# A change to a kernel

A Trainium2 kernel in Tile. Each change is traced through the code before it is run; then its result is given, and at the end why.

## The inputs

From the reference program:

~~~python
D_MODEL = 1024
BATCH = 1
SEQ = 1024
DEPTH = 1
N_HEADS = 16
N_KV_GROUPS = 2
HEADS_PER_GROUP = N_HEADS // N_KV_GROUPS
HEAD_DIM = 64
NSA_WIDTH = N_HEADS * HEAD_DIM
KV_WIDTH = N_KV_GROUPS * HEAD_DIM
CMP_BLOCK = 32
CMP_STRIDE = 16
CMP_HIDDEN = 256
SEL_BLOCK = 64
N_SELECT = 8
WINDOW = 512
Q_BLOCK = 128
CONV_WIDTH = D_MODEL
CONV_KERNEL = 31
REL_BUCKETS = 32
REL_MAX_DIST = 128
EPS = 1e-6
MASK_VALUE = -1e30
FORCE_SCORE = 1e6
IN_WIDTH = NSA_WIDTH + 6 * KV_WIDTH + 3 * N_HEADS + NSA_WIDTH + 3 * CONV_WIDTH + 2 * D_MODEL
kernel_name = "hybrid_conformer_conv_nsa_gated_block"
_first_inputs = setup_inputs
_narrow_inputs = setup_inputs
~~~

The reference program's inputs, by name, type and shape:

~~~text
x: float32 [1, 1024, 1024]
norm_in_g: float32 [1, 1024]
w_in: float32 [1, 1024, 7984]
pos_ck: float32 [1, 32, 64]
w_ck1: float32 [1, 2048, 256]
w_ck2: float32 [1, 256, 64]
pos_cv: float32 [1, 32, 64]
w_cv1: float32 [1, 2048, 256]
w_cv2: float32 [1, 256, 64]
rel_bias: float32 [32, 16]
conv_w: float32 [1, 31, 1024]
conv_b: float32 [1, 1024]
conv_ln_g: float32 [1, 1024]
conv_ln_b: float32 [1, 1024]
w_conv_proj: float32 [1, 1024, 1024]
w_nsa_proj: float32 [1, 1024, 1024]
w_out: float32 [1, 1024, 1024]
norm_f_g: float32 [1024]
~~~

## The kernel

This version passes the check below. Parts that the changes do not touch are left out, as marked.

~~~python
from contextlib import ExitStack
import concourse.bass as bass
import concourse.tile as tile
from concourse import mybir
from concourse.masks import make_identity
from concourse._compat import with_exitstack
F32 = mybir.dt.float32
F32R = mybir.dt.float32r
AF = mybir.ActivationFunctionType
ALU = mybir.AluOpType
AX = mybir.AxisListType
PSUM = bass.MemoryType.PSUM
DRAM = bass.MemoryType.DRAM
P = 128
S = 1024
D = 1024
KT = D // P
NB = S // P
HALF = 512
NH = 16
HG = 8
DK = 64
NC = 63
TAPS = 31
EPS = 1e-6
BIG = 1e30
FORCE = 1e6
GONE = -3e6
TINY = 2.0 ** -126
C_Q = 0
C_KC = 1024
C_VC = 1152
C_KS = 1280
C_VS = 1408
C_KW = 1536
C_VW = 1664
C_ZN = 1840
C_GA = 2864
C_GB = 3888
C_ZC = 4912
C_MG = 5936
K_EDGE = 0
K_ROW = 384
K_KEEP = 385
K_ADD = 449
K_COLS = 513
LOW = -1000000
@with_exitstack
def hybrid_block(ctx, tc, x, norm_in_g, w_in, pos_ck, w_ck1, w_ck2, pos_cv, w_cv1, w_cv2,
# ... lines 50 to 52 left out
    x, w_in, out = x[0], w_in[0], out[0]
    def f(ap):
        return ap.bitcast(F32)
    def sub_low(eng, low, full, high):
        eng.tensor_tensor(low, full, f(high), op=ALU.subtract)
    const = ctx.enter_context(tc.tile_pool(name="const", bufs=1))
    big = ctx.enter_context(tc.tile_pool(name="big", bufs=1))
    wp = ctx.enter_context(tc.tile_pool(name="wp", bufs=2))
    dram = ctx.enter_context(tc.tile_pool(name="dram", bufs=1, space=DRAM))
    ident = const.tile([P, P], F32, name="ident")
    make_identity(nc, ident)
    ones = const.tile([P, P], F32, name="ones")
    nc.vector.memset(ones, 1.0)
    cs = const.tile([P, K_COLS], F32, name="cs")
    gates = const.tile([P, NB, 48], F32, name="gates")
    vec = const.tile([P, KT, 40], F32, name="vec")
    V_G, V_CB, V_LG, V_LB, V_CW = 0, 1, 2, 3, 4
    kca = const.tile([P, 2, DK], F32R, name="kca")
    kcb = const.tile([P, 2, DK], F32R, name="kcb")
    vcm = const.tile([P, 2, 2, P], F32R, name="vcm")
    QD = dram.tile([2, D, S], F32, name="QD")
    KD = dram.tile([2, 2, P, S], F32, name="KD")
    VD = dram.tile([2, 2, S, 192], F32, name="VD")
    ZD = dram.tile([D, S], F32, name="ZD")
    YD = dram.tile([2, D, S], F32, name="YD")
    GD = dram.tile([2 * D, S], F32, name="GD")
    OD = dram.tile([2, D, S], F32, name="OD")
    MD = dram.tile([D, S], F32, name="MD")
    TD = dram.tile([NH, P, 384], F32, name="TD")
    KP = 4
    def load_w(src):
        raw = wp.tile([P, KP, P], F32, tag="raw", name="raw", bufs=3)
        nc.sync.dma_start(raw, src.rearrange("(k p) n -> p k n", p=P))
        return raw
    def split_w(src, kq):
        raw = load_w(src[kq * KP * P:(kq + 1) * KP * P, :])
        wh = wp.tile([P, KP, P], F32R, tag="wh", name="wh", bufs=3)
        wl = wp.tile([P, KP, P], F32R, tag="wl", name="wl", bufs=3)
        nc.scalar.activation(wh, raw, AF.Copy)
        sub_low(nc.gpsimd, wl, raw, wh)
        return wh, wl
    def mm_tile(src, acts, mk):
        pss = [mk(), mk()]
        for kq in range(KT // KP):
            wh, wl = split_w(src, kq)
            for hf in range(2):
                mh, ml = acts[0][hf], acts[1][hf]
                for k in range(KP):
                    kk = kq * KP + k
                    nc.tensor.matmul(pss[hf], wh[:, k, :], mh[:, kk, :], start=(kk == 0), stop=False)
                    nc.tensor.matmul(pss[hf], wh[:, k, :], ml[:, kk, :], start=False, stop=False)
                    nc.tensor.matmul(pss[hf], wl[:, k, :], mh[:, kk, :], start=False, stop=(kk == KT - 1))
        return pss
    def rsqrt_mean(pool, ss, n, w, tag):
        v = pool.tile([P, w], F32, tag=f"{tag}v", name=f"{tag}v")
        s = pool.tile([P, w], F32, tag=f"{tag}s", name=f"{tag}s")
        y = pool.tile([P, w], F32, tag=f"{tag}y", name=f"{tag}y")
        parts = ss if isinstance(ss, list) else [ss]
        pw = w // len(parts)
        for j, part in enumerate(parts):
# ... lines 113 to 120 left out
    def big_pair():
        return [[big.tile([P, KT, HALF], F32R, tag=f"b{part}{hf}", name="act") for hf in range(2)]
                for part in range(2)]
    hT = big_pair()
    with ExitStack() as c1:
        pp = c1.enter_context(tc.tile_pool(name="pp", bufs=8, space=PSUM))
        def bank():
            return pp.tile([P, HALF], F32, tag="mm", name="mm")
        with ExitStack() as c0:
            p0 = c0.enter_context(tc.tile_pool(name="p0", bufs=1))
            xts = []
            for t in range(NB):
                xt = p0.tile([P, D], F32, tag="xt", name="xt", bufs=8)
                (nc.sync if t % 2 == 0 else nc.scalar).dma_start(xt, x[t * P:(t + 1) * P])
                xts.append(xt)
            rows = p0.tile([P, D], F32, name="rows")
# ... lines 137 to 147 left out
            bk = p0.tile([32, 384], F32, name="bk")
            rb = p0.tile([32, NH], F32, name="rb")
# ... lines 150 to 153 left out
            tv = p0.tile([NH, 384], F32, name="tv")
# ... lines 155 to 157 left out
            for hf in range(2):
                ss = p0.tile([P, 4], F32, tag="ss", name="ss", bufs=2)
                for j in range(4):
                    sq = p0.tile([P, D], F32, tag="sq", name="sq", bufs=2)
# ... lines 162 to 173 left out
        pc = c1.enter_context(tc.tile_pool(name="pc", bufs=1, reuse_waits="tile"))
        st = c1.enter_context(tc.tile_pool(name="st", bufs=2, reuse_waits="tile"))
        cv = pc.tile([P, KT, S], F32, name="cv")
        csum = pc.tile([P, S], F32, name="csum")
# ... lines 178 to 197 left out
        def pump(n):
            while n > 0 and taps:
                try:
                    next(taps[0])
                    n -= 1
                except StopIteration:
                    taps.pop(0)
        def project(col, evac, n=6):
            for hf, ps in enumerate(mm_tile(w_in[:, col:col + P], hT, bank)):
                evac(hf, ps)
            pump(n)
        def glu_pair(c0):
            us = []
            for ct in (c0, c0 + 1):
                u = pc.tile([P, TAPS - 1 + S], F32, tag="u", name="u", bufs=3)
                nc.gpsimd.memset(u[:, 0:TAPS - 1], 0.0)
                sg = st.tile([P, S], F32, tag="sg", name="sg", bufs=2)
                def ev_b(hf, ps):
                    nc.scalar.activation(sg[:, hf * HALF:(hf + 1) * HALF], ps, AF.Sigmoid)
                def ev_a(hf, ps):
                    o = TAPS - 1 + hf * HALF
                    nc.vector.tensor_tensor(u[:, o:o + HALF], ps, sg[:, hf * HALF:(hf + 1) * HALF], op=ALU.mult)
# ... lines 220 to 224 left out
        with ExitStack() as c2:
            cp = c2.enter_context(tc.tile_pool(name="cp", bufs=1, reuse_waits="tile"))
            w2s = []
            hidT = []
            for br, (col, pos, w1, w2) in enumerate(((C_KC, pos_ck, w_ck1, w_ck2), (C_VC, pos_cv, w_cv1, w_cv2))):
                w2t = cp.tile([P, 2, DK], F32, tag="w2t", name="w2t", bufs=2)
                nc.sync.dma_start(w2t, w2[0].rearrange("(l p) n -> p l n", p=P))
                prow = cp.tile([P, P], F32, tag="prow", name="prow", bufs=2)
# ... lines 233 to 236 left out
                posT = cp.tile([P, 16], F32, tag="posT", name="posT", bufs=2)
                nc.vector.tensor_copy(posT, pt[:, 0:16])
                xg = [cp.tile([P, 512], F32, tag=f"xg{g}", name="xg") for g in range(2)]
                def ev_x(hf, ps, xg=xg):
                    for g in range(2):
                        for s in range(2):
                            src = ps[g * DK:(g + 1) * DK, :].rearrange("p (m s) -> p m s", s=2)[:, :, s]
                            nc.scalar.activation(xg[g][s * DK:(s + 1) * DK, hf * 256:(hf + 1) * 256], src, AF.Copy)
                project(col, ev_x)
                xp = cp.tile([P, 16, P], F32, tag="xp", name="xp")
# ... lines 247 to 255 left out
                for q in range(4):
                    w1t = cp.tile([P, 4, 256], F32, tag="w1t", name="w1t", bufs=2)
# ... lines 258 to 261 left out
                sgh = cp.tile([P, 256], F32, tag="sgh", name="sgh", bufs=2)
# ... lines 263 to 267 left out
                if br == 0:
                    w2d = cp.tile([P, 2, P], F32, name="w2d")
                    for e in range(2):
                        nc.vector.tensor_copy(w2d[:, :, e * DK:(e + 1) * DK], w2t)
                    ht = cp.tile([P, 2, P], F32, name="ht")
# ... lines 273 to 284 left out
                else:
                    nc.vector.memset(f(vcm), 0.0)
                    for g in range(2):
                        hv = cp.tile([P, 2, P], F32, tag="hv", name="hv", bufs=2)
                        nc.gpsimd.memset(hv, 0.0)
                        for e in range(2):
                            nc.vector.tensor_copy(
                                hv[:, :, e * DK:e * DK + NC],
                                tp[:, 0:256].rearrange("p (j c) -> p j c", j=2)[:, :, g * NC:(g + 1) * NC])
                        vp = bank()
                        for j in range(2):
                            nc.tensor.matmul(vp[:, 0:DK], hv[:, j, :], w2t[:, j, :], start=(j == 0), stop=(j == 1))
                        for e in range(2):
                            r = slice(e * DK, (e + 1) * DK)
                            h0 = e * DK
                            l0 = DK - h0
                            nc.scalar.activation(vcm[r, g, e, h0:h0 + DK], vp[r, 0:DK], AF.Copy)
                            sub_low(nc.vector, vcm[r, g, e, l0:l0 + DK], vp[r, 0:DK], vcm[r, g, e, h0:h0 + DK])
        def ev_k(br):
            def ev(hf, ps):
                kh = st.tile([P, HALF], F32R, tag="eh", name="eh", bufs=2)
                kl = st.tile([P, HALF], F32R, tag="el", name="el", bufs=2)
                nc.scalar.activation(kh, ps, AF.Copy)
                sub_low(nc.vector, kl, ps, kh)
                sl = slice(hf * HALF, (hf + 1) * HALF)
                nc.sync.dma_start(KD[br, 0, :, sl], f(kh))
                nc.sync.dma_start(KD[br, 1, :, sl], f(kl))
            return ev
# ... lines 313 to 315 left out
        with ExitStack() as c2:
            cp = c2.enter_context(tc.tile_pool(name="cpv", bufs=1, reuse_waits="tile"))
            NV = 304
            raw = cp.tile([P, KT, NV], F32, name="rawv")
            wvh = cp.tile([P, KT, NV], F32R, name="wvh")
            wvl = cp.tile([P, KT, NV], F32R, name="wvl")
# ... lines 322 to 325 left out
            for t in range(NB):
                ps = bank()
                tk = slice(t * P, (t + 1) * P)
                tq = slice(t % 4 * P, (t % 4 + 1) * P)
                for k in range(KT):
                    hh, hl = (hT[part][t // 4][:, k, tq] for part in range(2))
                    nc.tensor.matmul(ps[:, 0:NV], hh, wvh[:, k, :], start=(k == 0), stop=False)
                    nc.tensor.matmul(ps[:, 0:NV], hh, wvl[:, k, :], start=False, stop=False)
                    nc.tensor.matmul(ps[:, 0:NV], hl, wvh[:, k, :], start=False, stop=(k == KT - 1))
                nc.scalar.activation(gates[:, t, :], ps[:, 256:NV], AF.Sigmoid)
                vt = st.tile([P, 4, 192], F32R, tag="vt", name="vt", bufs=2)
                pv = ps[:, 0:256].rearrange("p (a d) -> p a d", a=4)
                nc.scalar.activation(vt[:, :, 0:DK], pv, AF.Copy)
                nc.scalar.activation(vt[:, :, 2 * DK:3 * DK], pv, AF.Copy)
                sub_low(nc.vector, vt[:, :, DK:2 * DK], pv, vt[:, :, 0:DK])
                for br in range(2):
                    for g in range(2):
                        nc.sync.dma_start(VD[g, br, tk, :], f(vt[:, 2 * br + g, :]))
                pump(2)
        glu_pair(4)
        for t in range(KT):
            if t == 4:
                glu_pair(6)
            def ev_q(hf, ps):
                qh = st.tile([P, HALF], F32R, tag="eh", name="eh", bufs=2)
                ql = st.tile([P, HALF], F32R, tag="el", name="el", bufs=2)
                nc.scalar.activation(qh, ps, AF.Copy, scale=-DK ** -0.5)
                nc.vector.scalar_tensor_tensor(ql, ps, -DK ** -0.5, f(qh), op0=ALU.mult, op1=ALU.subtract)
                sl = slice(hf * HALF, (hf + 1) * HALF)
                nc.sync.dma_start(QD[0, t * P:(t + 1) * P, sl], f(qh))
                nc.sync.dma_start(QD[1, t * P:(t + 1) * P, sl], f(ql))
            project(C_Q + t * P, ev_q)
        for t in range(KT):
            def ev_zn(hf, ps):
                zs = st.tile([P, HALF], F32, tag="zs", name="zs", bufs=2)
                nc.scalar.activation(zs, ps, AF.Sigmoid)
                nc.vector.tensor_tensor(zs, ps, zs, op=ALU.mult)
                nc.sync.dma_start(ZD[t * P:(t + 1) * P, hf * HALF:(hf + 1) * HALF], zs)
            project(C_ZN + t * P, ev_zn, 8)
        pump(10 ** 6)
        lnp = c1.enter_context(tc.tile_pool(name="lnp", bufs=1, reuse_waits="tile"))
        mu = lnp.tile([P, S], F32, name="mu")
        for hf in range(2):
# ... lines 369 to 372 left out
        vsum = lnp.tile([P, S], F32, name="vsum")
        for k in range(KT):
            nc.vector.tensor_tensor(cv[:, k, :], cv[:, k, :], mu, op=ALU.subtract)
            sq = lnp.tile([P, S], F32, tag="sq", name="sq", bufs=2) if k else vsum
# ... lines 377 to 380 left out
        for hf in range(2):
            nc.tensor.matmul(pvs[hf], ones, vsum[:, hf * HALF:(hf + 1) * HALF], start=True, stop=True)
        rs = rsqrt_mean(lnp, pvs, D, S, "l")
        for k in range(KT):
            sg = st.tile([P, S], F32, tag="sg", name="sg", bufs=2)
# ... lines 386 to 391 left out
        for t in range(KT):
            def ev_zc(hf, ps):
                sl = slice(hf * HALF, (hf + 1) * HALF)
                zs = st.tile([P, HALF], F32, tag="zs", name="zs", bufs=2)
                nc.scalar.activation(zs, ps, AF.Sigmoid)
                nc.vector.tensor_tensor(zs, ps, zs, op=ALU.mult)
                nc.vector.tensor_tensor(zs, zs, cv[:, t, sl], op=ALU.mult)
                yh = st.tile([P, HALF], F32R, tag="eh", name="eh", bufs=2)
                yl = st.tile([P, HALF], F32R, tag="el", name="el", bufs=2)
                nc.scalar.activation(yh, zs, AF.Copy)
                sub_low(nc.vector, yl, zs, yh)
                nc.sync.dma_start(YD[0, t * P:(t + 1) * P, sl], f(yh))
                nc.sync.dma_start(YD[1, t * P:(t + 1) * P, sl], f(yl))
            project(C_ZC + t * P, ev_zc)
    pf = ctx.enter_context(tc.tile_pool(name="pf", bufs=2, space=PSUM))
    def fbank():
        return pf.tile([P, HALF], F32, tag="f", name="fb")
    with ExitStack() as c3:
        psS = c3.enter_context(tc.tile_pool(name="psS", bufs=3, space=PSUM))
        psT = c3.enter_context(tc.tile_pool(name="psT", bufs=2, space=PSUM))
        psO = c3.enter_context(tc.tile_pool(name="psO", bufs=1, space=PSUM))
        gp = c3.enter_context(tc.tile_pool(name="gp", bufs=1, reuse_waits="tile"))
        ap = c3.enter_context(tc.tile_pool(name="ap", bufs=2, reuse_waits="tile"))
        sp = c3.enter_context(tc.tile_pool(name="sp", bufs=2, reuse_waits="tile"))
        def merge_gates():
            for j in range(2 * KT):
                for hf, ps in enumerate(mm_tile(w_in[:, C_MG + j * P:C_MG + (j + 1) * P], hT, fbank)):
                    sl = slice(hf * HALF, (hf + 1) * HALF)
                    mg = ap.tile([P, HALF], F32, tag="mg", name="mg", bufs=1)
                    nc.scalar.activation(mg, ps, AF.Copy)
                    nc.sync.dma_start(GD[j * P:(j + 1) * P, sl], mg)
                yield
        filler = merge_gates()
        def fill(n):
            with tc.high_priority(offset=LOW):
                for _ in range(n):
                    next(filler, None)
        for g in range(2):
            K = {}
            V = {}
            for br in range(2):
                ka = gp.tile([P, S], F32R, tag=f"ka{br}", name="ka")
                kb = gp.tile([P, S], F32R, tag=f"kb{br}", name="kb")
                for part in range(2):
                    src = KD[br, part, g * DK:(g + 1) * DK, :]
                    nc.sync.dma_start(f(ka[part * DK:(part + 1) * DK, :]), src)
                    nc.sync.dma_start(f(kb[(1 - part) * DK:(2 - part) * DK, :]), src)
                vt = gp.tile([P, NB, 192], F32R, tag=f"v{br}", name="v")
                nc.sync.dma_start(f(vt), VD[g, br].rearrange("(c p) n -> p c n", p=P))
                K[br] = (ka, kb)
                V[br] = vt
            bt = gp.tile([P, HG, 256], F32, tag="bt", name="bt")
            for h8 in range(HG):
                row = TD[g * HG + h8].rearrange("p n -> (p n)")
                nc.sync.dma_start(bt[:, h8, :], row[127:127 + P * 383].rearrange("(p n) -> p n", n=383)[:, 0:256])
            bc = gp.tile([P, HG, 72], F32, tag="bc", name="bc")
            nc.gpsimd.memset(bc[:, :, 0:56], 0.0)
            nc.gpsimd.tensor_copy(bc[:, :, 56:72], bt.rearrange("p h (e s) -> p h e s", s=16)[:, :, :, 15])
            def select(qp):
                q = sp.tile([P, HG, 256], F32R, tag="q", name="q", bufs=2)
                for part in range(2):
                    nc.sync.dma_start(
                        f(q[part * DK:(part + 1) * DK]),
                        QD[part, g * 512:(g + 1) * 512, qp * 256:(qp + 1) * 256].rearrange("(h d) n -> d h n", h=HG))
                pcs, masks = [], []
                for b in range(2):
                    i = 2 * qp + b
                    cn = 8 * i + 7
                    sc = psS.tile([P, HALF], F32, tag="s", name="sb").rearrange("p (h c) -> p h c", h=HG)
                    for h8 in range(HG):
                        lhs = q[:, h8, b * P:(b + 1) * P]
                        nc.tensor.matmul(sc[:, h8, :], lhs, kca[:, g, :], start=True, stop=False)
                        nc.tensor.matmul(sc[:, h8, :], lhs, kcb[:, g, :], start=False, stop=True)
                    lt = sp.tile([P, HG, DK], F32, tag="lt", name="lt", bufs=2)
                    pcm = sp.tile([P, HG, DK], F32, tag="pcm", name="pcm", bufs=2)
                    nc.gpsimd.memset(pcm, 0.0)
                    L = lt[:, :, 0:cn]
                    nc.vector.tensor_tensor(L, sc[:, :, 0:cn], bc[:, :, 65 - 8 * i:72], op=ALU.add)
                    mn = sp.tile([P, HG], F32, tag="mn", name="mn")
                    nc.vector.tensor_reduce(mn, L, axis=AX.X, op=ALU.min)
                    nc.vector.tensor_tensor(L, L, mn.unsqueeze(2).broadcast_to([P, HG, cn]), op=ALU.subtract)
                    nc.scalar.activation(L, L, AF.Exp, scale=-1.0)
                    sm = sp.tile([P, HG], F32, tag="sm", name="sm")
                    nc.vector.tensor_reduce(sm, L, axis=AX.X, op=ALU.add)
                    nc.vector.tensor_scalar(sm, sm, 1e-30, None, op0=ALU.max)
                    rc = sp.tile([P, HG], F32, tag="rc", name="rc")
# ... lines 478 to 480 left out
                    if i < 4:
                        rg = sp.tile([P, HG], F32, tag="rg", name="rg")
                        if i == 0:
                            nc.vector.scalar_tensor_tensor(rg, rc, cs[:, K_ROW:K_ROW + 1], gc,
                                                           op0=ALU.mult, op1=ALU.mult)
                        else:
                            nc.vector.tensor_tensor(rg, rc, gc, op=ALU.mult)
                        nc.vector.tensor_tensor(pcm[:, :, 0:cn], L, rg.unsqueeze(2).broadcast_to([P, HG, cn]), op=ALU.mult)
                    else:
                        nc.vector.tensor_tensor(L, L, rc.unsqueeze(2).broadcast_to([P, HG, cn]), op=ALU.mult)
                        nc.vector.scalar_tensor_tensor(L, L, TINY, L, op0=ALU.is_ge, op1=ALU.mult)
                        nc.gpsimd.tensor_tensor(pcm[:, :, 0:cn], L, gc.unsqueeze(2).broadcast_to([P, HG, cn]), op=ALU.mult)
                        ih = sp.tile([P, 68], F32, tag="ih", name="ih")
                        nc.gpsimd.memset(ih, 0.0)
                        nc.vector.tensor_reduce(ih[:, 1:1 + cn], L.rearrange("p h c -> p c h"), axis=AX.X, op=ALU.add)
                        im = sp.tile([P, 16], F32, tag="im", name="im")
                        nc.vector.tensor_reduce(im, ih[:, 1:65].rearrange("p (j w) -> p j w", w=4), axis=AX.X, op=ALU.add)
# ... lines 498 to 501 left out
                        m8 = sp.tile([P, 8], F32, tag="m8", name="m8")
                        nc.vector.max(m8, im)
                        rp = sp.tile([P, 16], F32, tag="rp", name="rp")
                        nc.vector.match_replace(rp, m8, im, GONE)
                        msk = sp.tile([P, 16], F32, tag="msk", name="msk", bufs=4)
                        nc.vector.tensor_scalar(msk, rp, 0.5 * (GONE - FORCE), BIG, op0=ALU.is_gt, op1=ALU.mult)
                    pcs.append(pcm)
                    masks.append(msk)
                pch, pcl = [], []
                for hp2 in range(2):
                    tp = psT.tile([P, HALF], F32, tag="t", name="tb")
                    for hq in range(2):
                        hp = 2 * hp2 + hq
                        for b in range(2):
                            nc.tensor.transpose(tp[:, (2 * hq + b) * P:(2 * hq + b + 1) * P],
                                                pcs[b][:, 2 * hp:2 * hp + 2, :].rearrange("p h c -> p (h c)"), ident)
                    th = sp.tile([P, HALF], F32R, tag="pch", name="pch", bufs=3)
                    tl = sp.tile([P, HALF], F32R, tag="pcl", name="pcl", bufs=3)
# ... lines 520 to 524 left out
            def scores(q, h8, b, qp, br, msk):
# ... lines 526 to 532 left out
                elif n == 640:
                    cuts = [384, 256]
                else:
                    cuts = [HALF, n - HALF]
                pt = ap.tile([P, S if br == 0 else 640], F32, tag=f"p{br}", name="p", bufs=3)
                ac = ap.tile([P, 4], F32, tag="ac", name="ac", bufs=8)
                lhs = q[:, h8, b * P:(b + 1) * P]
                pieces = []
                o = 0
                for w in cuts:
                    s = psS.tile([P, HALF], F32, tag="s", name="sb")
                    ks = slice(first * P + o, first * P + o + w)
                    nc.tensor.matmul(s[:, 0:w], lhs, ka[:, ks], start=True, stop=False)
                    nc.tensor.matmul(s[:, 0:w], lhs, kb[:, ks], start=False, stop=True)
                    fw = min(max(far - o, 0), w)
                    if fw:
# ... lines 549 to 555 left out
                    if fw < w:
                        if br == 0 and i >= 4:
                            cm = ap.tile([P, P], F32, tag="cm", name="cm", bufs=3)
# ... lines 559 to 576 left out
            def softmax(parts, h8, qp, br):
                sm = ap.tile([P, 2], F32, tag="smx", name="smx", bufs=4)
                rc = ap.tile([P, 2], F32, tag="rcx", name="rcx", bufs=4)
                for b, (pt, n, mn) in enumerate(parts):
                    nc.scalar.activation(pt[:, 0:n], pt[:, 0:n], AF.Exp, bias=mn, scale=-1.0, accum_out=sm[:, b:b + 1])
                nc.vector.tensor_scalar(sm, sm, 1e-30, None, op0=ALU.max)
                nc.vector.reciprocal(rc, sm)
                gcol = (1 + br) * NH + g * HG + h8
                for b, (pt, n, mn) in enumerate(parts):
                    nc.gpsimd.tensor_scalar(pt[:, 0:n], pt[:, 0:n], rc[:, b:b + 1],
                                            gates[:, 2 * qp + b, gcol:gcol + 1], op0=ALU.mult, op1=ALU.mult)
            def weigh(O, parts, e, qp, br, last):
                lo = [0 if br == 0 else max(0, 2 * qp + b - 4) for b in range(2)]
                units = []
                for c in range(lo[0], 2 * qp + 2):
                    bs = [b for b in range(2) if lo[b] <= c <= 2 * qp + b]
                    units.append((c, bs))
                units.sort(key=lambda u: len(u[1]))
                banks, cur, used = [], [], 0
                for u in units:
                    if used + len(u[1]) > 4:
                        banks.append(cur)
                        cur, used = [], 0
                    cur.append((u, used))
                    used += len(u[1])
                banks.append(cur)
                for bi, bk in enumerate(banks):
                    tp = psT.tile([P, HALF], F32, tag="t", name="tb")
                    w = 0
                    for (c, bs), o in bk:
                        for j, b in enumerate(bs):
                            k0 = (c - lo[b]) * P
                            nc.tensor.transpose(tp[:, (o + j) * P:(o + j + 1) * P], parts[b][0][:, k0:k0 + P], ident)
                        w = (o + len(bs)) * P
                    th = ap.tile([P, HALF], F32R, tag="th", name="th", bufs=2)
                    tl = ap.tile([P, HALF], F32R, tag="tl", name="tl", bufs=2)
                    nc.scalar.activation(th[:, 0:w], tp[:, 0:w], AF.Copy)
                    sub_low(nc.vector, tl[:, 0:w], tp[:, 0:w], th[:, 0:w])
                    for ui, ((c, bs), o) in enumerate(bk):
                        lhs = V[br][:, c, e * DK:e * DK + P]
                        dst = O[:, e * 256 + bs[0] * P:e * 256 + (bs[-1] + 1) * P]
                        sl = slice(o * P, (o + len(bs)) * P)
                        end = last and bi == len(banks) - 1 and ui == len(bk) - 1
                        nc.tensor.matmul(dst, lhs, th[:, sl], start=False, stop=False)
                        nc.tensor.matmul(dst, lhs, tl[:, sl], start=False, stop=end)
            def attend(qp, sel):
                q, masks, pch, pcl = sel
                for hp in range(HG // 2):
                    fr = slice(g * 512 + hp * P, g * 512 + (hp + 1) * P)
                    tk = slice(qp * 256, (qp + 1) * 256)
                    zt = ap.tile([P, 256], F32, tag="zt", name="zt", bufs=2)
                    nc.sync.dma_start(zt, ZD[fr, tk])
                    O = psO.tile([P, HALF], F32, tag="o", name="ob")
                    for e in range(2):
                        h8 = 2 * hp + e
                        parts = {}
                        for br in (1, 0):
                            parts[br] = [scores(q, h8, b, qp, br, masks[b]) for b in range(2)]
                            softmax(parts[br], h8, qp, br)
                        sl = slice((hp % 2) * 256, (hp % 2 + 1) * 256)
                        dst = O[:, e * 256:(e + 1) * 256]
                        nc.tensor.matmul(dst, vcm[:, g, e, :], pch[hp // 2][:, sl], start=True, stop=False)
                        nc.tensor.matmul(dst, vcm[:, g, e, :], pcl[hp // 2][:, sl], start=False, stop=False)
                        weigh(O, parts[1], e, qp, 1, False)
                        weigh(O, parts[0], e, qp, 0, True)
                    ot = ap.tile([P, 256], F32, tag="ot", name="ot", bufs=2)
                    lo, hi = slice(0, DK), slice(DK, P)
                    nc.scalar.activation(ot[lo], O[hi, 0:256], AF.Copy)
                    nc.scalar.activation(ot[hi], O[lo, 256:512], AF.Copy)
                    nc.vector.tensor_tensor(ot[lo], O[lo, 0:256], ot[lo], op=ALU.add)
                    nc.vector.tensor_tensor(ot[hi], O[hi, 256:512], ot[hi], op=ALU.add)
                    nc.gpsimd.tensor_tensor(ot, ot, zt, op=ALU.mult)
                    oh = ap.tile([P, 256], F32R, tag="oh", name="oh", bufs=2)
                    ol = ap.tile([P, 256], F32R, tag="ol", name="ol", bufs=2)
                    nc.scalar.activation(oh, ot, AF.Copy)
                    sub_low(nc.gpsimd, ol, ot, oh)
                    nc.sync.dma_start(OD[0, fr, tk], f(oh))
                    nc.sync.dma_start(OD[1, fr, tk], f(ol))
                    if hp % 2:
                        fill(1)
            order = [0, 1, 2, 3]
            sels = {order[0]: select(order[0])}
            for n, qp in enumerate(order):
                if n + 1 < len(order):
                    sels[order[n + 1]] = select(order[n + 1])
                attend(qp, sels.pop(qp))
        fill(10 ** 3)
    ctx.enter_context(tc.high_priority(offset=2 * LOW))
    def load_big(src):
        acts = big_pair()
        for part in range(2):
            for hf in range(2):
                for q in range(2):
                    nc.sync.dma_start(
                        f(acts[part][hf][:, 4 * q:4 * q + 4, :]),
                        src[part, q * HALF:(q + 1) * HALF, hf * HALF:(hf + 1) * HALF].rearrange("(k p) n -> p k n", p=P))
        return acts
    ep = ctx.enter_context(tc.tile_pool(name="ep", bufs=2, reuse_waits="tile"))
    pe = ctx.enter_context(tc.tile_pool(name="pe", bufs=6, space=PSUM, reuse_waits="tile"))
    def ebank():
        return pe.tile([P, HALF], F32, tag="e", name="eb")
    ya = load_big(YD)
    for t in range(KT):
        for hf, ps in enumerate(mm_tile(w_conv_proj[0][:, t * P:(t + 1) * P], ya, ebank)):
            sl = slice(hf * HALF, (hf + 1) * HALF)
            gt = ep.tile([P, HALF], F32, tag="gt", name="gt", bufs=2)
            nc.sync.dma_start(gt, GD[t * P:(t + 1) * P, sl])
            nc.scalar.activation(gt, gt, AF.Sigmoid)
            mt = ep.tile([P, HALF], F32, tag="mt", name="mt", bufs=2)
            nc.vector.tensor_tensor(mt, ps, gt, op=ALU.mult)
            nc.sync.dma_start(MD[t * P:(t + 1) * P, sl], mt)
    oa = load_big(OD)
    mgh = ep.tile([P, KT, S], F32R, name="mgh", bufs=1)
    mgl = ep.tile([P, KT, S], F32R, name="mgl", bufs=1)
    for t in range(KT):
        for hf, ps in enumerate(mm_tile(w_nsa_proj[0][:, t * P:(t + 1) * P], oa, ebank)):
            sl = slice(hf * HALF, (hf + 1) * HALF)
            gt = ep.tile([P, HALF], F32, tag="gt", name="gt", bufs=2)
            nc.sync.dma_start(gt, GD[D + t * P:D + (t + 1) * P, sl])
            nc.scalar.activation(gt, gt, AF.Sigmoid)
            mt = ep.tile([P, HALF], F32, tag="mt", name="mt", bufs=2)
            nc.sync.dma_start(mt, MD[t * P:(t + 1) * P, sl])
            nc.vector.tensor_tensor(gt, ps, gt, op=ALU.mult)
            nc.vector.tensor_tensor(gt, gt, mt, op=ALU.add)
            nc.scalar.activation(mgh[:, t, sl], gt, AF.Copy)
            sub_low(nc.vector, mgl[:, t, sl], gt, mgh[:, t, sl])
    gf = ep.tile([P, D], F32, name="gf", bufs=1)
    nc.sync.dma_start(gf, norm_f_g.unsqueeze(0).broadcast_to([P, D]))
    x0 = big.tile([P, NB, HALF], F32, tag="b01", name="x0")
    ss = ep.tile([P, NB, 2], F32, name="ss", bufs=1)
    for dh in range(2):
        tg = ep if dh == 0 else big
        woh = tg.tile([P, KT, HALF], F32R, tag="woh" if dh == 0 else "b00", name="woh", bufs=1)
        wol = tg.tile([P, KT, HALF], F32R, tag="wol" if dh == 0 else "b10", name="wol", bufs=1)
# ... lines 711 to 718 left out
        for t in range(NB):
            tk = slice(t * P, (t + 1) * P)
            ds_ = slice(dh * HALF, (dh + 1) * HALF)
            xt = ep.tile([P, HALF], F32, tag="gt", name="xr", bufs=2)
            nc.sync.dma_start(xt, x[tk, ds_])
            ps = ebank()
            for k in range(KT):
                nc.tensor.matmul(ps, mgh[:, k, tk], woh[:, k, :], start=(k == 0), stop=False)
                nc.tensor.matmul(ps, mgh[:, k, tk], wol[:, k, :], start=False, stop=False)
                nc.tensor.matmul(ps, mgl[:, k, tk], woh[:, k, :], start=False, stop=(k == KT - 1))
            sq = ep.tile([P, HALF], F32, tag="mt", name="sq", bufs=2)
            dst = x0[:, t, :] if dh == 0 else xt
            nc.vector.tensor_tensor(dst, ps, xt, op=ALU.add)
            nc.scalar.activation(sq, dst, AF.Square, accum_out=ss[:, t, dh:dh + 1])
            if dh:
                s1 = ep.tile([P, 1], F32, tag="s1", name="s1")
                nc.vector.tensor_tensor(s1, ss[:, t, 0:1], ss[:, t, 1:2], op=ALU.add)
                r = rsqrt_mean(ep, s1, D, 1, "f")
                ot = ep.tile([P, D], F32, tag="ot", name="ot", bufs=2)
# ... lines 738 to 763 left out
_INS = ["x", "norm_in_g", "w_in", "pos_ck", "w_ck1", "w_ck2", "pos_cv", "w_cv1", "w_cv2", "rel_bias", "conv_w",
        "conv_b", "conv_ln_g", "conv_ln_b", "w_conv_proj", "w_nsa_proj", "w_out", "norm_f_g"]
def kernel(**inputs):
# ... lines 767 to 775 left out
    for name, a in given.items():
        arrays[f"in_{name}_dram"] = a
        args.append(nc.dram_tensor(f"in_{name}_dram", a.shape, _mybir.dt.from_np(a.dtype), kind="ExternalInput").ap())
    args.append(nc.dram_tensor("out_0_dram", (1, S, D), F32, kind="ExternalOutput").ap())
# ... lines 780 to 784 left out
~~~

## The check

Each version is built for the chip and then run in the instruction-level simulator with its race detector on. The run must end, and the outputs must be finite and agree with the reference within bounds. A version can fail by a data race, a semaphore race, a deadlock, NaN or inf, wrong values, a read of memory that it has not written, or a refusal by the build. The simulator fills memory that was never written with NaN and refuses most reads of bytes that still belong to an earlier tile. Tile gives a tile its slot at its first write; tiles of one tag take their slots in the order in which the code first writes them, while other ready work may be reordered; a deadlock over slots is found when the kernel is built.

## Change 1, to the kernel above

~~~diff
--- before.py
+++ after.py
@@ -91,6 +91,17 @@
         nc.scalar.activation(wh, raw, AF.Copy)
         sub_low(nc.gpsimd, wl, raw, wh)
         return wh, wl
+    def mm_seq(src, acts, mk):
+        ws = [split_w(src, kq) for kq in range(KT // KP)]
+        for hf in range(2):
+            ps = mk()
+            mh, ml = acts[0][hf], acts[1][hf]
+            for kk in range(KT):
+                (wh, wl), k = ws[kk // KP], kk % KP
+                nc.tensor.matmul(ps, wh[:, k, :], mh[:, kk, :], start=(kk == 0), stop=False)
+                nc.tensor.matmul(ps, wh[:, k, :], ml[:, kk, :], start=False, stop=False)
+                nc.tensor.matmul(ps, wl[:, k, :], mh[:, kk, :], start=False, stop=(kk == KT - 1))
+            yield hf, ps
     def mm_tile(src, acts, mk):
         pss = [mk(), mk()]
         for kq in range(KT // KP):
@@ -403,21 +414,22 @@
                 nc.sync.dma_start(YD[0, t * P:(t + 1) * P, sl], f(yh))
                 nc.sync.dma_start(YD[1, t * P:(t + 1) * P, sl], f(yl))
             project(C_ZC + t * P, ev_zc)
-    pf = ctx.enter_context(tc.tile_pool(name="pf", bufs=2, space=PSUM))
+    pf = ctx.enter_context(tc.tile_pool(name="pf", bufs=1, space=PSUM))
+    ev = ctx.enter_context(tc.tile_pool(name="ev", bufs=2, reuse_waits="tile"))
     def fbank():
         return pf.tile([P, HALF], F32, tag="f", name="fb")
     with ExitStack() as c3:
         psS = c3.enter_context(tc.tile_pool(name="psS", bufs=3, space=PSUM))
-        psT = c3.enter_context(tc.tile_pool(name="psT", bufs=2, space=PSUM))
+        psT = c3.enter_context(tc.tile_pool(name="psT", bufs=3, space=PSUM))
         psO = c3.enter_context(tc.tile_pool(name="psO", bufs=1, space=PSUM))
         gp = c3.enter_context(tc.tile_pool(name="gp", bufs=1, reuse_waits="tile"))
         ap = c3.enter_context(tc.tile_pool(name="ap", bufs=2, reuse_waits="tile"))
         sp = c3.enter_context(tc.tile_pool(name="sp", bufs=2, reuse_waits="tile"))
         def merge_gates():
             for j in range(2 * KT):
-                for hf, ps in enumerate(mm_tile(w_in[:, C_MG + j * P:C_MG + (j + 1) * P], hT, fbank)):
+                for hf, ps in mm_seq(w_in[:, C_MG + j * P:C_MG + (j + 1) * P], hT, fbank):
                     sl = slice(hf * HALF, (hf + 1) * HALF)
-                    mg = ap.tile([P, HALF], F32, tag="mg", name="mg", bufs=1)
+                    mg = ev.tile([P, HALF], F32, tag="ev", name="mg")
                     nc.scalar.activation(mg, ps, AF.Copy)
                     nc.sync.dma_start(GD[j * P:(j + 1) * P, sl], mg)
                 yield
@@ -426,6 +438,7 @@
             with tc.high_priority(offset=LOW):
                 for _ in range(n):
                     next(filler, None)
+        fill(2 * KT)
         for g in range(2):
             K = {}
             V = {}
@@ -448,23 +461,26 @@
             nc.gpsimd.memset(bc[:, :, 0:56], 0.0)
             nc.gpsimd.tensor_copy(bc[:, :, 56:72], bt.rearrange("p h (e s) -> p h e s", s=16)[:, :, :, 15])
             def select(qp):
-                q = sp.tile([P, HG, 256], F32R, tag="q", name="q", bufs=2)
-                for part in range(2):
-                    nc.sync.dma_start(
-                        f(q[part * DK:(part + 1) * DK]),
-                        QD[part, g * 512:(g + 1) * 512, qp * 256:(qp + 1) * 256].rearrange("(h d) n -> d h n", h=HG))
+                q = []
+                for hp in range(HG // 2):
+                    qt = sp.tile([P, 2, 256], F32R, tag="q", name="q", bufs=6)
+                    for part in range(2):
+                        r0 = g * 512 + hp * P
+                        nc.sync.dma_start(
+                            f(qt[part * DK:(part + 1) * DK]),
+                            QD[part, r0:r0 + P, qp * 256:(qp + 1) * 256].rearrange("(h d) n -> d h n", h=2))
+                    q += [qt[:, 0, :], qt[:, 1, :]]
                 pcs, masks = [], []
                 for b in range(2):
                     i = 2 * qp + b
                     cn = 8 * i + 7
                     sc = psS.tile([P, HALF], F32, tag="s", name="sb").rearrange("p (h c) -> p h c", h=HG)
                     for h8 in range(HG):
-                        lhs = q[:, h8, b * P:(b + 1) * P]
+                        lhs = q[h8][:, b * P:(b + 1) * P]
                         nc.tensor.matmul(sc[:, h8, :], lhs, kca[:, g, :], start=True, stop=False)
                         nc.tensor.matmul(sc[:, h8, :], lhs, kcb[:, g, :], start=False, stop=True)
                     lt = sp.tile([P, HG, DK], F32, tag="lt", name="lt", bufs=2)
-                    pcm = sp.tile([P, HG, DK], F32, tag="pcm", name="pcm", bufs=2)
-                    nc.gpsimd.memset(pcm, 0.0)
+                    nc.gpsimd.memset(lt[:, :, cn:DK], 0.0)
                     L = lt[:, :, 0:cn]
                     nc.vector.tensor_tensor(L, sc[:, :, 0:cn], bc[:, :, 65 - 8 * i:72], op=ALU.add)
                     mn = sp.tile([P, HG], F32, tag="mn", name="mn")
@@ -485,14 +501,14 @@
                                                            op0=ALU.mult, op1=ALU.mult)
                         else:
                             nc.vector.tensor_tensor(rg, rc, gc, op=ALU.mult)
-                        nc.vector.tensor_tensor(pcm[:, :, 0:cn], L, rg.unsqueeze(2).broadcast_to([P, HG, cn]), op=ALU.mult)
+                        nc.vector.tensor_tensor(L, L, rg.unsqueeze(2).broadcast_to([P, HG, cn]), op=ALU.mult)
                     else:
                         nc.vector.tensor_tensor(L, L, rc.unsqueeze(2).broadcast_to([P, HG, cn]), op=ALU.mult)
                         nc.vector.scalar_tensor_tensor(L, L, TINY, L, op0=ALU.is_ge, op1=ALU.mult)
-                        nc.gpsimd.tensor_tensor(pcm[:, :, 0:cn], L, gc.unsqueeze(2).broadcast_to([P, HG, cn]), op=ALU.mult)
                         ih = sp.tile([P, 68], F32, tag="ih", name="ih")
                         nc.gpsimd.memset(ih, 0.0)
                         nc.vector.tensor_reduce(ih[:, 1:1 + cn], L.rearrange("p h c -> p c h"), axis=AX.X, op=ALU.add)
+                        nc.gpsimd.tensor_tensor(L, L, gc.unsqueeze(2).broadcast_to([P, HG, cn]), op=ALU.mult)
                         im = sp.tile([P, 16], F32, tag="im", name="im")
                         nc.vector.tensor_reduce(im, ih[:, 1:65].rearrange("p (j w) -> p j w", w=4), axis=AX.X, op=ALU.add)
                         nc.vector.tensor_tensor(im, im, ih[:, 0:64].rearrange("p (j w) -> p j w", w=4)[:, :, 0], op=ALU.add)
@@ -505,7 +521,7 @@
                         nc.vector.match_replace(rp, m8, im, GONE)
                         msk = sp.tile([P, 16], F32, tag="msk", name="msk", bufs=4)
                         nc.vector.tensor_scalar(msk, rp, 0.5 * (GONE - FORCE), BIG, op0=ALU.is_gt, op1=ALU.mult)
-                    pcs.append(pcm)
+                    pcs.append(lt)
                     masks.append(msk)
                 pch, pcl = [], []
                 for hp2 in range(2):
@@ -534,9 +550,9 @@
                     cuts = [384, 256]
                 else:
                     cuts = [HALF, n - HALF]
-                pt = ap.tile([P, S if br == 0 else 640], F32, tag=f"p{br}", name="p", bufs=3)
+                pt = ap.tile([P, S if br == 0 else 640], F32, tag=f"p{br}", name="p", bufs=4)
                 ac = ap.tile([P, 4], F32, tag="ac", name="ac", bufs=8)
-                lhs = q[:, h8, b * P:(b + 1) * P]
+                lhs = q[h8][:, b * P:(b + 1) * P]
                 pieces = []
                 o = 0
                 for w in cuts:
@@ -608,8 +624,8 @@
                             k0 = (c - lo[b]) * P
                             nc.tensor.transpose(tp[:, (o + j) * P:(o + j + 1) * P], parts[b][0][:, k0:k0 + P], ident)
                         w = (o + len(bs)) * P
-                    th = ap.tile([P, HALF], F32R, tag="th", name="th", bufs=2)
-                    tl = ap.tile([P, HALF], F32R, tag="tl", name="tl", bufs=2)
+                    th = ap.tile([P, HALF], F32R, tag="th", name="th", bufs=3)
+                    tl = ap.tile([P, HALF], F32R, tag="tl", name="tl", bufs=3)
                     nc.scalar.activation(th[:, 0:w], tp[:, 0:w], AF.Copy)
                     sub_low(nc.vector, tl[:, 0:w], tp[:, 0:w], th[:, 0:w])
                     for ui, ((c, bs), o) in enumerate(bk):
@@ -639,28 +655,25 @@
                         nc.tensor.matmul(dst, vcm[:, g, e, :], pcl[hp // 2][:, sl], start=False, stop=False)
                         weigh(O, parts[1], e, qp, 1, False)
                         weigh(O, parts[0], e, qp, 0, True)
-                    ot = ap.tile([P, 256], F32, tag="ot", name="ot", bufs=2)
+                    ot = ap.tile([P, 256], F32, tag="ot", name="ot", bufs=1)
                     lo, hi = slice(0, DK), slice(DK, P)
                     nc.scalar.activation(ot[lo], O[hi, 0:256], AF.Copy)
                     nc.scalar.activation(ot[hi], O[lo, 256:512], AF.Copy)
                     nc.vector.tensor_tensor(ot[lo], O[lo, 0:256], ot[lo], op=ALU.add)
                     nc.vector.tensor_tensor(ot[hi], O[hi, 256:512], ot[hi], op=ALU.add)
                     nc.gpsimd.tensor_tensor(ot, ot, zt, op=ALU.mult)
-                    oh = ap.tile([P, 256], F32R, tag="oh", name="oh", bufs=2)
-                    ol = ap.tile([P, 256], F32R, tag="ol", name="ol", bufs=2)
+                    oh = ap.tile([P, 256], F32R, tag="oh", name="oh", bufs=1)
+                    ol = ap.tile([P, 256], F32R, tag="ol", name="ol", bufs=1)
                     nc.scalar.activation(oh, ot, AF.Copy)
                     sub_low(nc.gpsimd, ol, ot, oh)
                     nc.sync.dma_start(OD[0, fr, tk], f(oh))
                     nc.sync.dma_start(OD[1, fr, tk], f(ol))
-                    if hp % 2:
-                        fill(1)
             order = [0, 1, 2, 3]
             sels = {order[0]: select(order[0])}
             for n, qp in enumerate(order):
                 if n + 1 < len(order):
                     sels[order[n + 1]] = select(order[n + 1])
                 attend(qp, sels.pop(qp))
-        fill(10 ** 3)
     ctx.enter_context(tc.high_priority(offset=2 * LOW))
     def load_big(src):
         acts = big_pair()
@@ -671,20 +684,20 @@
                         f(acts[part][hf][:, 4 * q:4 * q + 4, :]),
                         src[part, q * HALF:(q + 1) * HALF, hf * HALF:(hf + 1) * HALF].rearrange("(k p) n -> p k n", p=P))
         return acts
+    ya = load_big(YD)
+    for t in range(KT):
+        for hf, ps in mm_seq(w_conv_proj[0][:, t * P:(t + 1) * P], ya, fbank):
+            sl = slice(hf * HALF, (hf + 1) * HALF)
+            gt = ev.tile([P, HALF], F32, tag="ev", name="gt")
+            nc.sync.dma_start(gt, GD[t * P:(t + 1) * P, sl])
+            nc.scalar.activation(gt, gt, AF.Sigmoid)
+            mt = ev.tile([P, HALF], F32, tag="ev", name="mt")
+            nc.vector.tensor_tensor(mt, ps, gt, op=ALU.mult)
+            nc.sync.dma_start(MD[t * P:(t + 1) * P, sl], mt)
     ep = ctx.enter_context(tc.tile_pool(name="ep", bufs=2, reuse_waits="tile"))
-    pe = ctx.enter_context(tc.tile_pool(name="pe", bufs=6, space=PSUM, reuse_waits="tile"))
+    pe = ctx.enter_context(tc.tile_pool(name="pe", bufs=7, space=PSUM, reuse_waits="tile"))
     def ebank():
         return pe.tile([P, HALF], F32, tag="e", name="eb")
-    ya = load_big(YD)
-    for t in range(KT):
-        for hf, ps in enumerate(mm_tile(w_conv_proj[0][:, t * P:(t + 1) * P], ya, ebank)):
-            sl = slice(hf * HALF, (hf + 1) * HALF)
-            gt = ep.tile([P, HALF], F32, tag="gt", name="gt", bufs=2)
-            nc.sync.dma_start(gt, GD[t * P:(t + 1) * P, sl])
-            nc.scalar.activation(gt, gt, AF.Sigmoid)
-            mt = ep.tile([P, HALF], F32, tag="mt", name="mt", bufs=2)
-            nc.vector.tensor_tensor(mt, ps, gt, op=ALU.mult)
-            nc.sync.dma_start(MD[t * P:(t + 1) * P, sl], mt)
     oa = load_big(OD)
     mgh = ep.tile([P, KT, S], F32R, name="mgh", bufs=1)
     mgl = ep.tile([P, KT, S], F32R, name="mgl", bufs=1)
~~~

### Trace

1. The hunks, in order.
- `mm_seq`: new generator; loads both weight pieces (tags `raw`, `wh`, `wl`, 3 slots each), then one PSUM tile per half.
- `pf` 2 to 1 bank; new SBUF pool `ev`, 2 slots of [128, 512] fp32; `psT` 2 to 3 banks.
- `merge_gates` uses `mm_seq`; `mg` moves from `ap` to `ev`.
- `fill(2 * KT)` before the `g` loop.
- `q`: one [128, 8, 256] tile with 2 slots becomes four [128, 2, 256] tiles per `select`, tag `q`, 6 slots.
- `pcm` removed; `lt[:, :, cn:DK]` zeroed; products written in place into `L`; the gate product moves below the `ih` reduce; `pcs` holds `lt`.
- `p0`, `p1` 3 to 4 slots; `th`, `tl` 2 to 3; `ot`, `oh`, `ol` 2 to 1.
- `fill(1)` and `fill(10 ** 3)` removed.
- The conv projection moves above `ep`, using `mm_seq`, `fbank` and tag `ev`; `pe` 6 to 7 banks.

2. PSUM banks. Inside `c3`: `pf` 1 + `psS` 3 + `psT` 3 + `psO` 1 = 8. After `c3`: `pf` 1 + `pe` 7 = 8. Each tile is 512 fp32, one bank. Both sums fit the 8 banks.

3. `mm_seq` with one bank. `KT // KP` = 2, so two `wh` and two `wl` tiles are live out of 3 slots. Half 0: 24 matmuls, `start` at kk = 0, `stop` at kk = 7. The generator yields, so `nc.scalar.activation(mg, ps, AF.Copy)` is traced before the `mk()` of half 1. Half 1 waits only on that copy, and the copy needs an `ev` slot freed by an earlier store to `GD`. The next call's second `wh` waits on half 1 of this call, which needs nothing later. No cycle here. `fill(16)` runs j = 0 to 15; each `yield` follows the stores of its j, so all `GD` rows 0 to 2047 are written.

4. The in-place `L`. Is all of `lt` written before the transposes? i = 0: cn = 7, memset covers 7:64, the add covers 0:7. i = 7: cn = 63, memset covers 63:64. Full cover. For i ≥ 4 the `ih` reduce is traced before `nc.gpsimd.tensor_tensor(L, L, gc...)`, so it reads ungated values as before, and the write is ordered after that read. `lt` is SBUF, legal for GpSimd. Two `lt` tiles per `select`, 2 slots, freed by the transposes in the same `select`. Lines 478 to 480 are left out.

5. Addresses of `q`. g = 1, hp = 3: r0 = 512 + 384 = 896, rows 896 to 1023, heads 14 and 15; `q[6]`, `q[7]` match the old h8 = 6, 7. Values are unchanged.

6. Slots of `q`. Name tile A_k for `select(0)` and B_k for `select(1)`. Trace order: `select(0)`, `select(1)`, `attend(0)`. A0 to A3 take 4 slots, B0 and B1 take the last two. B2 needs the release of an A tile, B3 of a second. The last reader of A0 is `scores` in `attend(0)`, hp = 0, e = 1, through `lhs = q[h8][:, b * P:(b + 1) * P]`; that of A1 is in hp = 1. The old layout held 16 heads, two whole selects; the new one holds 12. So B2's load waits on work traced later. Can that work be moved ahead?

7. Tag `s` in `psS`. `select` allocates `sc = psS.tile([P, HALF], F32, tag="s", name="sb")`, and `scores` allocates `s = psS.tile([P, HALF], F32, tag="s", name="sb")`: one tag, 3 slots, first written in code order. The order is: S0 (select 0, b = 0), S1 (select 0, b = 1), S2 (select 1, b = 0), S3 (select 1, b = 1), S4 onward (`attend(0)`).
- S0, S1 read only A tiles, complete, and are released after the add into `L`.
- S2's first write is the matmul for h8 = 0, reading B0, which is loaded. It runs h8 = 0 to 3 on B0 and B1, then stalls at h8 = 4 on B2. It holds one slot.
- S3's first write also reads only B0 (`q[0][:, P:2P]`) and takes a freed slot. It stalls at h8 = 4 too.
- Two slots are held until B2 and B3 arrive. One slot remains for S4 onward.
First-write order alone does not block S4, so `attend(0)` has to run hp = 0 and hp = 1 scores on one slot.

8. Does one `s` slot suffice? Parts of `scores` are left out (lines 526 to 532, 549 to 555, 559 to 576). For qp = 0 the key span is at most 256 by `weigh`'s range c = 0 to 2qp + b, one piece or few. For qp = 1 onward the printed `cuts = [384, 256]` and `[HALF, n - HALF]` give two pieces. `pieces` may carry tiles past the `for w in cuts` loop; that is unseen. No certain stall follows from `s` alone.

9. The other tags on the path to freeing A0 and A1. A0 is last read in the scores of hp = 0, e = 1. The scores need `pt` slots: two per branch per head, 4 slots. Heads 0 and 1 fit without any `weigh`: A0 is released, and B2 can load. A1 needs heads 2 and 3, whose `pt` tiles need the release of those of heads 0 and 1. Their last readers are the transposes in `weigh`: `nc.tensor.transpose(tp[...], parts[b][0][:, k0:k0 + P], ident)`, the first writes of `tp = psT.tile([P, HALF], F32, tag="t", name="tb")`.

10. Tag `t` in `psT`. `select` allocates the same tag: `tp = psT.tile([P, HALF], F32, tag="t", name="tb")`, twice per call. Code order: T0, T1 (select 0), T2, T3 (select 1), T4 onward (`weigh` in `attend(0)`). T2's first write is the transpose of `pcs[0]`, the `lt` of select 1, b = 0. That needs `nc.vector.tensor_tensor(L, sc[:, :, 0:cn], ...)`, which reads all eight heads of S2, so it needs h8 = 6, 7 and therefore B3. T4 cannot be first written before T2 and T3, however many banks are free.

11. The chain. B3's load needs a second free `q` slot, from A1, A2, A3, B0, B1 or B2. B tiles are held until `attend(1)`. A1 needs the scores of head 2, whose `p1` tile is the fifth of that tag and needs a release. Each of the first four is released only by a `weigh` transpose into T4 or later. T4 follows T2; T2 needs S2 complete; S2 needs B3. A2 and A3 lie further behind in the same `p1` order. The cycle closes with no free link, and it uses printed lines only: g = 0, first trip.

12. The moved conv projection. `gt` and `mt` take both `ev` slots; `gt` is freed by the multiply, `mt` by its store, and the next half takes them in turn. `GD` rows are written in step 3, `YD` earlier. `load_big(YD)` reuses tags `b00` to `b11` after the last gate matmul reads `hT`. `ot`, `oh`, `ol` on one slot each are freed within their own hp. All closed.

13. SBUF per partition. `q` 16 to 12 KiB (−4), `pcm` −4, `mg` −2, `ev` +4, `p0` +4, `p1` +2.5, `th`/`tl` +4, `ot`/`oh`/`ol` −3: net +1.5 KiB in attention. The last phase carries +4 KiB for `ev`. Totals cannot be formed from the printed lines; a refusal for space stays possible only.

14. Weighing. The slot cycle of steps 6 to 11 holds on every schedule: `q` waits on `p1`, `p1` on tag `t`, tag `t` on `sc`, `sc` on `q`. A space refusal is merely possible. The forecast is a deadlock over slots found when the kernel is built.

Verdict before the run: it deadlocks (chance of passing: 7 in 100).

### Result

The version was refused by the build.

~~~text
ValueError: Not enough space for pool "ep" with 116.3125 kb per partition, max_allocated=0 in MemoryType.SB. There was 113.0625 kb per partition left
  Pool allocated at kernel.py:697
  line 794, in kernel: hybrid_block(tc, *args)
~~~

## Trying a fix

Pool "ep" needs 116.3125 kb per partition and 113.0625 remain: 3.25 short. The change opens `ev` in `ctx`; its two [128, 512] fp32 slots hold 4 kb until the kernel ends, though its last use precedes `ep`. Without them 117.0625 remain. An own stack, closed before `ep`, returns them and keeps both slots.
The refusal leaves steps 6 to 11 untested. Their cycle stands: two selects want eight `q` tiles, six slots exist, and B3's release lies behind tag `t`. More slots cost 2 kb each: the printed `gp`, `ap` and `sp` tiles already total about 112.6, so likely nothing fits. Tracing the next `select` after hp = 1 needs none: A0 and A1 are last read earlier, leaving A2, A3 and four B tiles.

~~~diff
--- before.py
+++ after.py
@@ -416,5 +416,6 @@
             project(C_ZC + t * P, ev_zc)
     pf = ctx.enter_context(tc.tile_pool(name="pf", bufs=1, space=PSUM))
-    ev = ctx.enter_context(tc.tile_pool(name="ev", bufs=2, reuse_waits="tile"))
+    c4 = ctx.enter_context(ExitStack())
+    ev = c4.enter_context(tc.tile_pool(name="ev", bufs=2, reuse_waits="tile"))
     def fbank():
         return pf.tile([P, HALF], F32, tag="f", name="fb")
@@ -669,9 +670,9 @@
                     nc.sync.dma_start(OD[0, fr, tk], f(oh))
                     nc.sync.dma_start(OD[1, fr, tk], f(ol))
+                    if hp == 1 and qp + 1 < len(order):
+                        sels[qp + 1] = select(qp + 1)
             order = [0, 1, 2, 3]
             sels = {order[0]: select(order[0])}
-            for n, qp in enumerate(order):
-                if n + 1 < len(order):
-                    sels[order[n + 1]] = select(order[n + 1])
+            for qp in order:
                 attend(qp, sels.pop(qp))
     ctx.enter_context(tc.high_priority(offset=2 * LOW))
@@ -695,4 +696,5 @@
             nc.vector.tensor_tensor(mt, ps, gt, op=ALU.mult)
             nc.sync.dma_start(MD[t * P:(t + 1) * P, sl], mt)
+    c4.close()
     ep = ctx.enter_context(tc.tile_pool(name="ep", bufs=2, reuse_waits="tile"))
     pe = ctx.enter_context(tc.tile_pool(name="pe", bufs=7, space=PSUM, reuse_waits="tile"))
~~~

`ep` should fit with 0.75 kb to spare. Every `q`, `s`, `t` and `pch` slot that a new `select` needs is then released by work traced before it; `pch[0]` too is last read at hp = 1, so three `pch` slots suffice. The attention pools keep their size. Risks are the left-out tiles and lines, closing `ev` while the priority context is open, and a further fault that the refusal hid. A pass is more likely than not. Chance of passing: 80 in 100.

The patched version passed the check.

The run confirms that returning the 4 kb of `ev` lets `ep` fit, and the patch cures the space fault for the check; the patched version was not run on a chip. It gives up part of the prefetch: the next `select` is traced only after hp = 1. No run tested that move alone, so "Their cycle stands" rests on the printed lines. The total of about 112.6 counts the printed `gp`, `ap` and `sp` tiles.

## Why change 1 failed

The rule is SBUF capacity: pools open together must fit a partition. The message states it. Before the change no `ev` stood under `ep`, and by the same figures `ep` fitted by 0.75 KiB.

`ep` did not shrink when the conv projection left it, because tags `gt` and `mt` are still used by the later projections.

On a chip. The build refuses this version, so no program exists and nothing reaches a chip.

The trace in hindsight. Step 13 saw the cause, "The last phase carries +4 KiB for `ev`", then assumed "Totals cannot be formed from the printed lines". They nearly can. In KiB, the printed `ep` tiles are `mgh` 32, `mgl` 32, `woh` 16, `wol` 16, `ot` 8, `gt` 4, `mt` 4 and `gf` 4, which is 116 before the small tiles. Beside `ep` stand `big` 64, `wp` 18, `const` about 8.8 and `ev` 4. The total is about 211.1 with the small tiles, against the roughly 208 KiB usable per partition that the Trainium skill page "SBUF — State Buffer" gives for trn2.

Step 14 therefore erred in "A space refusal is merely possible": it was certain. The cycle of steps 6 to 11 follows from the printed lines, but no run tested it: the first stopped at the space refusal, and the patched version traces the second `select` after hp = 1.

Step 8 is off by one in "For qp = 1 onward": at qp = 1 the span is at most 512 keys, and 640 is first reached at qp = 2.

To carry over. When a change opens or enlarges an SBUF pool, add up every pool that is open with it in each phase that it spans, above all the phase with the largest tiles. Do this sum before ranking a slot deadlock first, even when the new pool is only a few KiB.
